# A change to a kernel

A Trainium2 kernel in raw Bass. Each change is traced through the code before it is run; then its result is given, and at the end why.

## The inputs

From the reference program:

~~~python
D_MODEL = 1024
BATCH = 1
SEQ = 256
DEPTH = 1
GRID_W = 64
CTX_LEN = 256
N_MIXERS = 2
A_HEADS = 4
A_DK = 128
A_DV = 256
N_DIR = 2
CHUNK = 64
D_FF = 2816
EPS = 1e-6
A_PROJ = 2 * A_HEADS * A_DK + A_HEADS * A_DV + D_MODEL + 2 * N_DIR * A_HEADS
N_A = sum(1 for i in range(DEPTH) if i % N_MIXERS == 0)
N_B = DEPTH - N_A
DEPTH_2 = 2
N_A_LAYERS = DEPTH_2 // 2
N_B_LAYERS = DEPTH_2 - N_A_LAYERS
N_SUBLAYERS = 3
GLA_HEADS = 4
GLA_DK = D_MODEL // 2 // GLA_HEADS
GLA_DV = D_MODEL // GLA_HEADS
GLA_GATE_RANK = 16
GLA_TAU = 16.0
GLA_CHUNK = 64
MLA_HEADS = 8
QK_NOPE = 128
QK_ROPE = 64
V_HEAD = 128
KV_LORA = 256
Q_LORA = 384
ROPE_THETA = 10000.0
Q_BLOCK = 128
MAX_POS_OFFSET = 1024
_drawn_inputs = setup_inputs
def setup_inputs(seed=0):
    out = dict(first_inputs(seed))
    for name, value in second_inputs(seed + 1).items():
        if name != "x":
            out[name + "_2"] = value
    return out
def setup_inputs(seed=0):
    import zlib
    import numpy as np
    out = dict(_drawn_inputs(seed))
    spreads = {}
    factors = {'g_ffn': 3.145,
     'a_head_gain': 5.197,
     'f_b_conv': 8.0,
     'kv_cond_b_2': 8.0,
     'mla_g_q_2': 3.983}
    for name, (base, spread) in spreads.items():
        noise = np.random.default_rng([zlib.crc32(name.encode()), seed]).standard_normal(out[name].shape)
        drawn = base * np.exp(spread * noise) if base else spread * noise
        out[name] = __import__('jax').numpy.asarray(drawn.astype(out[name].dtype))
    for name, factor in factors.items():
        out[name] = (out[name] * factor).astype(out[name].dtype)
    return out
~~~

## The kernel

This version passes the check below. Parts that the changes do not touch are left out, as marked.

~~~python
import concourse.bass as bass
from concourse import mybir
from contextlib import ExitStack
import numpy as np
D, SEQ, FF = 1024, 256, 2816
P = 128
DT = D // P
FT = FF // P
HEADS, DK, DV, CHUNK = 4, 128, 256, 64
MLA_HEADS, ROPE, Q_LORA = 8, 64, 384
EPS = 1e-6
TILES = 16
# ... lines 13 to 26 left out
FIRST_MODS = 16
# ... lines 28 to 38 left out
_names = [("g_mix", 8), ("g_ffn", 8), ("g_final", 8), ("gain", 8), ("cw0", FT), ("cw1", FT), ("cw2", FT),
          ("cb", FT), ("norm_g", 96), ("kv_g", 8), ("g_out", 2), ("b_gla", 4), ("g_kv", 2), ("g_q", 3),
# ... lines 41 to 52 left out
N_CONST = _at
def build(nc, w_stream, m_stream, w_gup, xT, ctxT, c_cols, c_row, c2_row, cols_d, const_d,
# ... lines 55 to 57 left out
    LN_EXP = "natural_log_exp_and_others"
    ctx = ExitStack()
    with ctx:
        def sb(name, shape, dt=f32):
            return ctx.enter_context(nc.sbuf_tensor(name, shape, dt))
        sems = {}
        def sem(name):
            if name not in sems:
                sems[name] = ctx.enter_context(nc.semaphore(name))
            return sems[name]
        raw = sb("raw", [P, RAW_SLOTS, CW])
        raw_at = nc.sbuf_base - RAW_SLOTS * CW * 4
        wlo = nc.alloc_sbuf_tensor_at("wlo", [P, RAW_SLOTS, CW], f32r, offset=raw_at)
# ... lines 71 to 103 stand in the diff
        mrow = at("mrow", 4, [4, FIRST_MODS * P])
        hid_hi = at("hid_hi", 8, [P, FT, SEQ], f32r)
        hid_lo = at("hid_lo", 8 + FT, [P, FT, SEQ], f32r)
        XF = at("XF", 36, [P, DT, SEQ])
        XC = at("XC", 44, [P, DT, SEQ])
        gfin = at("gfin", 0, [P, D])
        GU = at("GU", 0, [P, 2, 2, SEQ])
        XN = at("XN", 4, [P, D])
        khi = at("khi", 52, [P, DT, SEQ], f32r)
        klo = at("klo", 60, [P, DT, SEQ], f32r)
        OUT = at("OUT", 52, [P, DT, SEQ])
        thb = at("thb", 0, [P, HEADS, 2, SEQ])
        chi = at("chi", 8, [P, DT, SEQ], f32r)
        OS = at("OS", 8, [P, DT, SEQ])
        clo = at("clo", 16, [P, DT, SEQ], f32r)
        EF = [at("EF0", 54, [P, 2, 4, SEQ]), at("EF1", 16, [P, 2, 4, SEQ])]
        Q = at("Q", 24, [P, HEADS, SEQ])
        K = at("K", 28, [P, HEADS, 2 * SEQ])
        V = at("V", 36, [P, 4, D])
# ... lines 123 to 128 left out
        GV = at("GV", 24, [P, 2, D])
# ... lines 130 to 135 left out
        kut = [at("kut0", 51, [P, 2, P]), rd[:, 0].rearrange("p (a b) -> p a b", a=2)]
        KN = at("KN", 0, [P, MLA_HEADS, SEQ])
        VM = at("VM", 8, [P, 2, D])
# ... lines 139 to 150 left out
        gf = at("gf", 54, [36, 512])
# ... lines 152 to 158 left out
        mx = sb("mx", [P, 2, 2])
        sm = sb("sm", [P, 2, 2])
        banks = ctx.enter_context(nc.psum_tensor("bank", [P, 8, 512], f32))
        bank = [banks[:, b] for b in range(8)]
        block = ctx.enter_context(nc.Block())
# ... lines 164 to 166 left out
        def cst(name):
            a, w = CON[name]
            return con[:, a:a + w]
# ... lines 170 to 172 left out
        s_hi, s_lo, s_pe = sem("chunk_rounded"), sem("chunk_rest"), sem("chunk_used")
# ... lines 174 to 180 left out
        def act_split(act, c):
            if c >= N_CHUNKS:
                return
            act.wait_ge(s_raw[c % RAW_SLOTS], 16 * (c // RAW_SLOTS + 1))
            if c >= HI_SLOTS:
                act.wait_ge(s_pe, c - HI_SLOTS + 1)
            nc.scalar.activation(w_hi(c, 0, CW), raw[:, c % RAW_SLOTS], ACT.Copy).then_inc(s_hi, 1)
        def dve_split(dve, c):
            if c >= N_CHUNKS:
                return
            units_ahead[c] = units[0]
            dve.wait_ge(s_hi, c + 1)
            nc.vector.tensor_tensor(w_lo(c, 0, CW), raw[:, c % RAW_SLOTS], w_hi(c, 0, CW).bitcast(f32),
                                    ALU.subtract).then_inc(s_lo, 1)
# ... lines 195 to 201 left out
        def mm3w(out, c, w, hi, lo, start):
            wh, wl = w_hi(c, w, w + 512), w_lo(c, w, w + 512)
            mm(out, hi, wh, start)
            mm(out, hi, wl, False)
            return mm(out, lo, wh, False)
        def mm3p(out, c, k, hi, lo, start):
# ... lines 208 to 210 left out
            mm(out, hi, wh, start)
            mm(out, hi, wl, False)
            return mm(out, lo, wh, False)
# ... lines 214 to 218 left out
        def pe_pair(pe, c, bk, hi=hhi, lo=hlo, last=True, wait=None, between=None):
            pe.wait_ge(s_lo, c + 1)
            for m in range(2):
                if m and between:
                    between()
                for k in range(DT):
                    if m == 0 and wait is not None:
                        pe.wait_ge(s_h, wait + k + 1)
                    ins = mm3(bank[bk][:, m * SEQ:(m + 1) * SEQ], c, m * DT + k, hi[:, k], lo[:, k], k == 0)
            if last:
                ins.then_inc(s_pe, 1)
        def pe_first_chunks(pe, u0, parts):
            for k in range(DT):
                pe.wait_ge(s_h, u0 + k + 1)
                for c, b, tiles in parts:
                    for m in range(tiles):
                        ins = mm3(b[:, m * SEQ:(m + 1) * SEQ], c, m * DT + k, hhi[:, k], hlo[:, k],
                                  k == 0 and m == 0)
                    if k == DT - 1:
                        ins.then_inc(s_pe, 1)
        def pe_wide(pe, c, k0, outs, his, los):
            pe.wait_ge(s_lo, c + 1)
            for n, o in enumerate(outs):
# ... lines 242 to 247 left out
        def out_bank(t, h):
            return bank[2 * t + h][:]
# ... lines 250 to 254 left out
        def pe_out_chunk(pe, c, k0, hi, lo, first):
            for g in range(2):
                for t, h in GROUPS:
                    ins = mm3w(out_bank(t, h), c, g * D + h * 512, tok(hi, k0 + g, t), tok(lo, k0 + g, t),
                               first and g == 0)
            ins.then_inc(s_pe, 1)
        def pe_out_last(pe, chunks, k0, hi, lo, mid=None):
            for i, (t, h) in enumerate(GROUPS):
                for n, c in enumerate(chunks):
                    for g in range(2):
# ... lines 265 to 267 left out
                        ins = mm3w(out_bank(t, h), c, g * D + h * 512, tok(hi, k, t), tok(lo, k, t), False)
# ... lines 269 to 272 left out
        s_sq, s_stat, s_rstd, s_ln = sem("squares"), sem("mean_square"), sem("rstd"), sem("log_mean_square")
        NORMS = [8, 8] + [2] * 4 + [2] * 4 + [2] + [3]
        N_X1, N_CTX, N_LSTM, N_GHEAD, N_KVL, N_QL = 0, 1, 2, 6, 10, 11
        def sq(n):
            return SQF if n < N_KVL else SQL
        def act_squares(act, n, src, wait=None, table=True):
            if table:
                act.preload_act_table_set(LN_EXP)
            for j in range(NORMS[n]):
                if wait is not None:
                    act.wait_ge(*wait(j))
                if n and j == 0:
                    act.wait_ge(s_stat, n)
                nc.scalar.activation(sq(n)[:, j], src(j), ACT.Square).then_inc(s_sq, 1)
        def pe_stat(pe, n):
            before = sum(NORMS[:n])
            if n:
                pe.wait_ge(s_ln, n)
            for j in range(NORMS[n]):
                pe.wait_ge(s_sq, before + j + 1)
                ins = mm(bank[7][:, (n % 2) * SEQ:(n % 2 + 1) * SEQ], ones, sq(n)[:, j], j == 0)
            ins.then_inc(s_stat, 1)
        def act_rstd(act, n, dim):
# ... lines 296 to 298 left out
            nc.scalar.activation(lnt[:], bank[7][:, (n % 2) * SEQ:(n % 2 + 1) * SEQ], ACT.Ln, bias=eps[:, 0:1],
                                 scale=1.0 / dim).then_inc(s_ln, 1)
            act.wait_ge(s_ln, n + 1)
            nc.scalar.activation(rstd[:, n % 2], lnt[:], ACT.Exp, scale=-0.5).then_inc(s_rstd, 1)
        def rs(n):
            return rstd[:, n % 2]
# ... lines 305 to 318 left out
        for _name in ("x1", "ctx", "f0", "f1", "gla", "f2", "f3", "kv", "mla", "f4"):
            MODULATED[_name] = _n
            _n += 8 if _name in ("x1", "ctx") else 4 if _name == "kv" else 10
        def dve_modulate(dve, n, A, sh, stage, src, hi=hhi, lo=hlo):
            u0 = U[stage]
            dve.wait_ge(s_rstd, n + 1)
            for j in range(DT + 1):
                if j < DT:
                    if u0 or j >= 3:
                        dve.wait_ge(s_h, u0 + max(j - 2, 0))
                    nc.vector.scalar_tensor_tensor(out=T[:, j % 3], in0=src[:, j], scalar=A(j), in1=rs(n),
                                                   op0=ALU.mult, op1=ALU.mult).then_inc(s_t, 1)
                if j:
                    k = j - 1
                    dve.wait_ge(s_hhi, u0 + k + 1)
                    nc.vector.scalar_tensor_tensor(out=lo[:, k], in0=T[:, k % 3], scalar=sh(k),
                                                   in1=hi[:, k].bitcast(f32), op0=ALU.add,
                                                   op1=ALU.subtract).then_inc(s_h, 1)
        def act_modulate(act, sh, stage, hi=hhi):
            t0 = MODULATED[stage]
            for j in range(DT):
                act.wait_ge(s_t, t0 + j + 1)
                nc.scalar.activation(hi[:, j], T[:, j % 3], ACT.Identity, bias=sh(j)).then_inc(s_hhi, 1)
        U, _n = {}, 0
# ... lines 343 to 368 left out
        def xrow(t, h):
            return X[:, t, h * 512:(h + 1) * 512]
# ... lines 371 to 390 left out
        def act_row_rstd(act, n, src, wait, out=False, between=None):
            for h in range(2):
                act.wait_ge(*wait(h))
# ... lines 394 to 407 left out
        def act_boundary(act, stage):
            pre = NEXT[stage]
            act.preload_act_table_set(LN_EXP)
            for t in range(2):
# ... lines 412 to 426 left out
                else:
                    act.wait_ge(s_tpn, turned_from(None) + 8 * t + 8)
                    nc.scalar.activation(OUT[:, 4:8, t * P:(t + 1) * P], four(bank[(7, 5)[t]][:]),
                                         ACT.Copy).then_inc(s_fo, 1)
# ... lines 431 to 434 left out
        def act_scaled(act, name, t, b):
            m0, _, q = PRE[name]
            p0 = turned_from("f3" if name == "kv" else name)
            act.wait_ge(s_h, U[name] + 2 * t)
# ... lines 439 to 453 left out
        def dve_pre_split(dve, name, t, b):
            hi, lo = (khi, klo) if name == "kv" else (hhi, hlo)
            t0, u0 = MODULATED[name] + 2 * t, U[name] + 2 * t
            if b is not None:
                part = lambda buf: buf[:, 4 * b:4 * b + 4, t * P:(t + 1) * P]
                dve.wait_ge(s_t, t0 + b + 1)
                nc.vector.tensor_copy(part(hi), TX[:, 4 * b:4 * b + 4]).then_inc(s_hhi, 1)
# ... lines 461 to 463 left out
            else:
                for j in range(DT + 1):
                    if j < DT:
                        dve.wait_ge(s_t, t0 + j + 1)
                        nc.vector.tensor_copy(tok(hi, j, 1), TX[:, j]).then_inc(s_hhi, 1)
# ... lines 469 to 487 left out
        def dve_update(dve, stage, t):
            x0 = XU[stage] + (4 if stage == "f0" else 2) * t
            for h in range(2):
                dve.wait_ge(s_tw, twc[0] - 1 + h)
                if stage in PLAIN:
                    nc.vector.tensor_tensor(xrow(t, h), xrow(t, h), TW[:, h], ALU.add).then_inc(s_xu, 1)
                else:
                    n = rn("post", stage, t)
                    dve.wait_ge(s_rr, n + 1)
                    nc.vector.scalar_tensor_tensor(out=xrow(t, h), in0=TW[:, h], scalar=rr[:, n:n + 1],
                                                   in1=xrow(t, h), op0=ALU.mult, op1=ALU.add).then_inc(s_xu, 1)
# ... lines 499 to 537 left out
        def act_gate_row(act, stage, banks):
# ... lines 539 to 542 left out
            for h in range(2):
                nc.scalar.activation(crow[:, h * 512:(h + 1) * 512], bank[banks[h]][:], ACT.Copy).then_inc(s_crow, 1)
        COND_UNITS = M_COND[0] - FIRST_MODS
        def dve_mod_unit(dve, u):
            dve.wait_ge(s_mod[u % 2], 16 * (u // 2 + 1))
            if u == COND_UNITS:
                dve.wait_ge(s_cb, 2)
# ... lines 550 to 553 left out
        def mods(dve, n):
            for _ in range(n):
                dve_mod_unit(dve, units[0])
                units[0] += 1
# ... lines 558 to 587 left out
        def mcol(a):
            return lambda j: mod[:, a + j:a + j + 1]
        def cq(q):
            return lambda j: coef[:, q, j:j + 1]
# ... lines 592 to 599 left out
        def pe_ffn(pe, f):
            c0, name = C_FFN[f], f"f{f}"
            pe.wait_ge(s_lo, c0 + 2)
            for t in range(2):
                for k in range(DT):
                    pe.wait_ge(s_h, U[name] + (2 + k + 1 if t else k // 4 + 1))
                    ins = mm3p(bank[4 + t][:], c0, k, tok(hhi, k, t), tok(hlo, k, t), k == 0)
# ... lines 607 to 612 left out
            def turn():
# ... lines 614 to 616 left out
                for n in range(2):
                    for m in range(2):
                        for t in range(2):
                            ins = nc.tensor.transpose(up_bank(n)[:, m * SEQ + t * P:m * SEQ + (t + 1) * P],
                                                      TW[:, t, n * SEQ + m * P:n * SEQ + (m + 1) * P], ident)
                ins.then_inc(s_ft, 1)
            for t in range(2, FT):
                pe.wait_ge(s_lo, c0 + t + 1)
# ... lines 625 to 634 left out
                for m in range(2):
                    if t == 2 and m:
                        pe.wait_ge(s_ub, 2 * f + 2)
                    for k in range(DT):
                        ins = mm2(bank[up_pair(t) + m][:], c0 + t, m * DT + k, hh[:, k], k == 0)
                ins.then_inc(s_pe, 1)
            pe.wait_ge(s_add, ADDS * (f + 1) - 1)
            if f == 3:
                pe.wait_ge(s_h, U["kv"] + 4)
            last = FT // 2 - 2
            for d in range(last):
                pe.wait_ge(s_lo, c0 + FT + d + 1)
# ... lines 647 to 654 left out
            pe.wait_ge(s_lo, c0 + FT + last + 2)
# ... lines 656 to 663 left out
        def conv_columns(t):
            return [cols[:, COL[n][0] + t:COL[n][0] + t + 1] for n in ("cw0", "cw1", "cw2", "cb")]
        def act_ffn(act, f, rows=lambda t: None, after=()):
            c0, after = C_FFN[f], dict(after)
            act_split(act, c0 + 2)
            act.wait_ge(s_fill, f + 1)
            nc.scalar.activation(TW[:, 0], bank[4][:], ACT.Copy).then_inc(s_ub, 1)
# ... lines 671 to 673 left out
            act_split(act, c0 + 3)
            act.wait_ge(s_pe, c0 + 2)
            nc.scalar.activation(TW[:, 1], bank[5][:], ACT.Copy).then_inc(s_ub, 1)
# ... lines 677 to 679 left out
            for t in range(FT):
# ... lines 681 to 683 left out
                else:
# ... lines 685 to 688 left out
                    nc.scalar.activation(GU[:, t % 2], banks[:, b:b + 2, SEQ:], ACT.Copy).then_inc(s_part, 1)
                    act_split(act, c0 + t + 3)
                    act.wait_ge(s_add, ADDS * f + t - 1)
                if f == 0:
                    w = conv_columns(t)
                    nc.scalar.activation(CG, gate, ACT.Identity, bias=w[3], scale=w[1]).then_inc(s_cstep, 1)
                    act.wait_ge(s_conv, t + 1)
                    gate = CG
                nc.scalar.activation(SG[:, t % 3], gate, ACT.Silu).then_inc(s_silu, 1)
                if t == 1:
                    act_split(act, c0 + t + 3)
                act.wait_ge(s_prod, FT * f + t + 1)
                nc.scalar.activation(hid_hi[:, t], T[:, t % 3], ACT.Copy).then_inc(s_hidhi, 1)
                rows(t)
            for d in range(FT // 2 - 1):
                act_split(act, c0 + FT + d + 3)
                if d == 2:
                    act_gate_row(act, f"f{f}", (4, 5))
                if d == 3 and f == 0:
                    act.wait_ge(s_gft, 1)
                    for h in range(2):
                        nc.scalar.activation(gfin[:, h * 512:(h + 1) * 512], bank[6 + h][:], ACT.Copy)\
# ... lines 711 to 716 left out
        def dve_ffn(dve, f, after_up=lambda t: None, after=()):
            c0, after = C_FFN[f], dict(after)
            def rest(t):
                dve.wait_ge(s_hidhi, FT * f + t + 1)
                nc.vector.tensor_tensor(hid_lo[:, t], T[:, t % 3], hid_hi[:, t].bitcast(f32),
                                        ALU.subtract).then_inc(s_hid, 1)
            for t in range(FT):
                for c in (2, 3) if t == 0 else () if t == 1 else (t + 2,):
                    dve_split(dve, c0 + c)
# ... lines 726 to 730 left out
                else:
# ... lines 732 to 735 left out
                    mods(dve, min(UP_UNITS[f][t], 1))
                if f == 0:
# ... lines 738 to 741 left out
                    nc.vector.scalar_tensor_tensor(out=CG[:, 64:256], in0=gate[:, 0:192], scalar=w[0], in1=CG[:, 64:256],
                                                   op0=ALU.mult, op1=ALU.add).then_inc(s_cstep, 1)
                    dve.wait_ge(s_cstep, 2 * t + 2)
                    nc.vector.scalar_tensor_tensor(out=CG[:, 0:192], in0=gate[:, 64:256], scalar=w[2], in1=CG[:, 0:192],
# ... lines 746 to 749 left out
                if t == 0:
                    dve.wait_ge(s_h, U["kv"] + 4 if f == 3 else U[f"f{f}"] + 10)
# ... lines 752 to 755 left out
                nc.vector.tensor_tensor(T[:, t % 3], SG[:, t % 3], value, ALU.mult).then_inc(s_prod, 1)
                mods(dve, UP_UNITS[f][t] if t < 2 else max(UP_UNITS[f][t] - 1, 0))
                after_up(t)
            rest(FT - 1)
            for d in range(FT // 2):
                dve_split(dve, c0 + FT + d + 2)
                mods(dve, DOWN_UNITS[f][d])
                if d in after:
                    after[d]()
        s_in = [sem(f"inputs_loaded{j}") for j in range(8)]
# ... lines 766 to 769 left out
        s_mrow, s_mT, s_mm0 = sem("first_mods_rows"), sem("first_mods_columns"), sem("first_mods_read")
        s_xt, s_xc = sem("x_tokens_transposed"), sem("x_tokens_copied")
        s_cb = sem("c_rows_silu")
        s_eps = sem("eps_set")
        s_qk, s_vb = sem("qk_bank_read"), sem("v_bank_read")
# ... lines 775 to 785 left out
            return bank[(6, 4)[h % 2]]
        def pe_lstm(pe):
            c = C_LSTM
            pe.wait_ge(s_c4, 1)
            for k in range(DT):
                pe.wait_ge(s_lo, k + 1)
                for g in range(4):
                    mm(bank[g][:], c4[:, k], w_hi(k, g * 512, (g + 1) * 512), k == 0)
                    ins = mm(bank[g][:], c4[:, k], w_lo(k, g * 512, (g + 1) * 512), False)
                ins.then_inc(s_pe, 1)
# ... lines 796 to 802 stand in the diff
            ins.then_inc(s_mT, 1)
            for t in range(2):
                for j in range(DT):
                    ins = nc.tensor.transpose(out_bank(t, j // 4)[:, (j % 4) * P:(j % 4 + 1) * P],
# ... lines 807 to 814 stand in the diff
                for k in range(DT):
                    if n == 0:
# ... lines 817 to 828 stand in the diff
            def values(j):
                pe_wide(pe, c + 5 + j, 4 * (j % 2), [bank[b + 4 * (j // 2)][:] for b in range(4)], his, los)
            pe.wait_ge(s_xc, 4)
            values(0)
            values(1)
            pe.wait_ge(s_qk, 6)
            values(2)
            def rows(h):
                if h:
                    pe.wait_ge(s_e, EXPS * h - 1)
# ... lines 839 to 843 left out
            def scores(h):
                if h:
                    pe.wait_ge(s_p, 2 * h)
                for st in range(4):
                    ins = mm(bank[st // 2][:, (st % 2) * SEQ:(st % 2 + 1) * SEQ], K[:, h, st * P:(st + 1) * P],
                             Q[:, h], True)
                ins.then_inc(s_s, 1)
            def denominators(h):
                for n, d in enumerate((1, 0)):
# ... lines 853 to 867 left out
            def output_gate(j):
                if j:
                    pe.wait_ge(s_os, j)
                pe_pair(pe, c + 9 + j, 4)
            def out_chunk(j):
                pe.wait_ge(s_lo, c + 14 + j)
                pe.wait_ge(s_h, U["lstm_y"] + 2 * j + 2)
                if j < 3:
                    pe_out_chunk(pe, c + 13 + j, 2 * j, hhi, hlo, j == 0)
                else:
                    pe_out_last(pe, (c + 16,), 6, hhi, hlo)
            pe.wait_ge(s_in[5], 16)
# ... lines 880 to 900 left out
            for h in range(HEADS):
# ... lines 902 to 910 left out
                pe_stat(pe, N_LSTM + h)
            pe.wait_ge(s_ad, HEADS)
            pe.wait_ge(s_y, 2 * HEADS - 2)
            pe_gate_row(pe, "lstm", (5, 6))
            out_chunk(2)
            out_chunk(3)
        def act_lstm(act):
            c = C_LSTM
            act.wait_ge(s_in[0], 16)
            nc.scalar.activation(scol[:], ccol[:], ACT.Silu).then_inc(s_scol, 1)
            act.wait_ge(s_scol, 1)
# ... lines 922 to 952 stand in the diff
                    nc.scalar.activation(V[:, b, half * 512:(half + 1) * 512], bank[b + 4 * half][:], ACT.Copy)\
                        .then_inc(s_vb, 1)
            for j in range(9):
                if j > 1:
                    act_split(act, c + j + 2)
                if j == 6:
                    values_read(0)
                if j == 4:
                    act.wait_ge(s_gr, 1)
                    alink(act, nc.scalar.activation(ga[:], gf[:], ACT.Abs))
# ... lines 963 to 967 left out
            def decay(h, d):
                e, b = EF[h % 2], bank[2 + d]
                if d:
                    act.wait_ge(s_bc, h + 1)
                    nc.scalar.activation(thb[:, h, 0], bank[2][:, SEQ:], ACT.Copy).then_inc(s_th, 1)
                    act.wait_ge(s_arg, 4 * h + 2)
                    nc.scalar.activation(thb[:, h, 1], b[:, SEQ:], ACT.Copy).then_inc(s_th, 1)
# ... lines 975 to 980 left out
                for st in range(2):
                    nc.scalar.activation(e[:, d, st], b[:, 0:SEQ], ACT.Exp,
                                         bias=uc[:, st, 32 * d + h:32 * d + h + 1]).then_inc(s_e, 1)
                nc.scalar.activation(e[:, d, 2:4], e[:, d, 2:4], ACT.Exp).then_inc(s_e, 1)
            def gate_read(j):
                act_split(act, c + 9 + j + 2)
                act.wait_ge(s_pe, c + 9 + j + 1)
                nc.scalar.activation(flat(OS[:, 2 * j:2 * j + 2]), bank[4][:], ACT.Copy).then_inc(s_os, 1)
            def magnitudes(h):
# ... lines 990 to 992 left out
                nc.scalar.activation(flat(rd[:]), bank[5][:], ACT.Abs).then_inc(s_ad, 1)
            def round_head(h):
                for j in (2 * h, 2 * h + 1):
                    act.wait_ge(s_y, j + 1)
                    nc.scalar.activation(hhi[:, j], T[:, j % 2], ACT.Copy).then_inc(s_hhi, 1)
# ... lines 998 to 1011 left out
            for h in range(HEADS):
                if 1 <= h < HEADS - 1:
                    magnitudes(h + 1)
                if h:
                    round_head(h - 1)
                    act_split(act, c + 14 + h)
                if h + 2 < HEADS:
                    decay(h + 2, 1)
                act_squares(act, N_LSTM + h, lambda j: head_bank(h)[:, j * SEQ:(j + 1) * SEQ],
# ... lines 1021 to 1026 left out
            round_head(HEADS - 1)
            act_split(act, c + 18)
        def dve_lstm(dve):
            c = C_LSTM
            nc.vector.memset(eps[:], EPS)
            nc.vector.memset(c4[:].bitcast(f32), 0.0).then_inc(s_eps, 1)
            nc.vector.memset(gi[:], 0.0)
            nc.vector.memset(ut[:], 0.0)
            nc.vector.memset(mt[:], 0.0)
            nc.vector.memset(th[:], 0.0)
# ... lines 1037 to 1047 stand in the diff
                                    bank[4][:, 0:4 * FIRST_MODS].rearrange("p (m t) -> p m t", t=2), AX.X, ALU.add)\
                .then_inc(s_mm0, 1)
            dve.wait_ge(s_mm0, 1)
            pm = CG[:, 0:2 * FIRST_MODS].rearrange("p (m t) -> p t m", t=2)
            nc.vector.tensor_tensor(modc[:], pm[:, 1], cols[:, 0:FIRST_MODS], ALU.add)
            link(dve, nc.vector.tensor_tensor(mod[:, 0:FIRST_MODS], pm[:, 0], cols[:, 0:FIRST_MODS], ALU.add))
# ... lines 1054 to 1073 stand in the diff
            nc.vector.tensor_copy(gi[0:4], g_all[0:4])
            nc.vector.tensor_copy(two(gi[32:36]), two(g_all[32:36])[:, :, ::-1])
            nc.vector.tensor_copy(gf[0:4], g_all[64:68])
            nc.vector.tensor_copy(two(gf[32:36]), two(g_all[96:100])[:, :, ::-1]).then_inc(s_gr, 1)
            mods(dve, 2)
            for j in range(2):
                dve_split(dve, c + 3 + j + 2)
                dve.wait_ge(s_pe, c + 3 + j + 1)
                for n in range(2):
                    a = 2 + 2 * j + n
                    nc.vector.tensor_scalar(K[:, 2 * j:2 * j + 2, (1 - n) * SEQ:(2 - n) * SEQ],
                                            bank[4 + a % 3][:].rearrange("p (m t) -> p m t", m=2),
                                            DK ** -0.5, None, ALU.mult).then_inc(s_qk, 1)
                mods(dve, 2)
            dve.wait_ge(s_ga, 1)
            link(dve, nc.vector.scalar_tensor_tensor(out=gf[:], in0=gf[:], scalar=0.0, in1=ga[:], op0=ALU.min,
                                                     op1=ALU.subtract))
            link(dve, nc.vector.tensor_tensor_scan(g_all[0:36], ones[0:36, 0:1].to_broadcast([36, 512]), gf[:], 0.0,
                                                   ALU.mult, ALU.add))
            link(dve, nc.vector.tensor_tensor(gi[:], gi[:], g_all[0:36], ALU.subtract))
            link(dve, nc.vector.tensor_tensor_scan(gf[:], gi[:], gi[:], 0.0, ALU.max, ALU.max))
            nc.vector.tensor_tensor(ga[:], gf[:], g_all[0:36], ALU.add).then_inc(s_gr, 1)
            nc.vector.tensor_copy(ut[0:4], gi[0:4])
            nc.vector.tensor_copy(two(ut[32:36]), two(gi[32:36])[:, :, ::-1])
            nc.vector.tensor_scalar(mt[0:4], gf[0:4, SEQ:], -1.0, None, ALU.mult)
            nc.vector.tensor_scalar(mt[32:36], gf[32:36, SEQ:][:, ::-1], -1.0, None, ALU.mult)
            mods(dve, 2)
            dve_split(dve, c + 7)
            mods(dve, 2)
            dve_split(dve, c + 8)
# ... lines 1104 to 1106 left out
            mods(dve, 2)
# ... lines 1108 to 1113 left out
            mods(dve, 2)
            dve_split(dve, c + 9)
            dve.wait_ge(s_uT, 1)
            nc.vector.tensor_copy(flat(uc[:]), bank[1][:, 0:144]).then_inc(s_uc, 1)
            mods(dve, 2)
            dve_split(dve, c + 10)
            dve.wait_ge(s_uc, 1)
            madd = cst("madd").rearrange("p (d s t) -> p d s t", d=2, s=2)
            def exponents(h):
                e = EF[h % 2]
                dve.wait_ge(s_bc, h + 1)
                for d in (1, 0):
# ... lines 1126 to 1129 left out
                    for st in range(2):
                        nc.vector.scalar_tensor_tensor(out=e[:, d, 2 + st], in0=bank[2 + d][:, 0:SEQ],
                                                       scalar=uc[:, 2 + st, 32 * d + h:32 * d + h + 1],
                                                       in1=madd[:, d, st], op0=ALU.add, op1=ALU.add)\
                            .then_inc(s_arg, 1)
            def weighted(h):
                dve.wait_ge(s_s, h + 1)
                for n, d in enumerate((1, 0)):
                    dve.wait_ge(s_e, EXPS * h + 3 * (n + 1))
                    for b in range(2):
                        e = flat(EF[h % 2][:, d, 2 * b:2 * b + 2])
                        ins = nc.vector.tensor_tensor(e, e, bank[b][:], ALU.mult)
                    ins.then_inc(s_p, 1)
            def normalise(h):
                e = EF[h % 2]
                dve.wait_ge(s_ad, h + 1)
                link(dve, nc.vector.tensor_tensor(flat(rd[:]), flat(rd[:]), flat(thb[:, h]), ALU.max))
                link(dve, nc.vector.reciprocal(flat(rd[:]), flat(rd[:])))
                for d in range(2):
                    ins = nc.vector.tensor_tensor(e[:, d], e[:, d], rd[:, d:d + 1].to_broadcast([P, 4, SEQ]),
# ... lines 1150 to 1152 left out
            def finish_head(h):
                dve.wait_ge(s_rstd, N_LSTM + h + 1)
                dve.wait_ge(s_sg, 1)
                dve.wait_ge(s_h, U["lstm_y"] + 2 * h)
                for v in range(2):
                    ins = nc.vector.scalar_tensor_tensor(out=T[:, v], in0=head_bank(h)[:, v * SEQ:(v + 1) * SEQ],
# ... lines 1159 to 1161 left out
                for v in range(2):
                    nc.vector.tensor_tensor(T[:, v], T[:, v], OS[:, 2 * h + v], ALU.mult).then_inc(s_y, 1)
                for v in range(2):
                    j = 2 * h + v
                    dve.wait_ge(s_hhi, U["lstm_y"] + j + 1)
                    nc.vector.tensor_tensor(hlo[:, j], T[:, v], hhi[:, j].bitcast(f32), ALU.subtract)\
                        .then_inc(s_h, 1)
            dve.wait_ge(s_in[5], 16)
            exponents(0)
            mods(dve, 2)
            dve_gate_coef(dve, "lstm")
            values_read(1)
            dve_split(dve, c + 11)
            weighted(0)
            mods(dve, 1)
            exponents(1)
            dve_split(dve, c + 12)
            weighted(1)
            for h in range(HEADS):
                normalise(h)
                if h == 0:
                    dve_split(dve, c + 13)
                    dve_split(dve, c + 14)
                else:
                    finish_head(h - 1)
                    if h > 1:
                        dve_split(dve, c + 14 + h)
                if h + 2 < HEADS:
                    exponents(h + 2)
                    if h == 1:
                        dve_split(dve, c + 15)
                    else:
                        mods(dve, 2)
                    weighted(h + 2)
                elif h == 2:
                    mods(dve, 2)
            mods(dve, 1)
# ... lines 1199 to 1201 left out
            dve_split(dve, c + 18)
        def pe_swiglu(pe, f):
            pe_ffn(pe, f)
        def act_swiglu(act, f):
            stage = f"f{f}"
            def rows(t):
                if f == 3 and t == 1:
                    act.dma_start(CG.bitcast(i32), pos_d.partition_broadcast(P)).then_inc(s_pos, 16)
# ... lines 1210 to 1245 left out
        def pe_gla(pe):
            c = C_GLA
            pe.wait_ge(s_lo, c + 2)
            for t in range(2):
                for k in range(DT):
                    pe.wait_ge(s_h, U["gla"] + (2 + k + 1 if t else k // 4 + 1))
                    ins = mm3w(bank[4 + t][:], c + k // 4, (k % 4) * 512, tok(hhi, k, t), tok(hlo, k, t), k == 0)
# ... lines 1253 to 1258 left out
            pe.wait_ge(s_lo, c + 3)
            for k in range(DT):
                ins = mm3(bank[6][:, 0:SEQ], c + 2, k, hhi[:, k], hlo[:, k], k == 0)
            ins.then_inc(s_pe, 1)
            pe_pair(pe, c + 3, 7)
# ... lines 1264 to 1270 left out
            pe_pair(pe, c + 4, 6)
            pe.wait_ge(s_gb, 2)
            pe_pair(pe, c + 5, 7)
            pe.wait_ge(s_zr, 2)
            pe_pair(pe, c + 6, 4)
            his = [lambda k, t=t: tok(hhi, k, t) for t in range(2)]
            los = [lambda k, t=t: tok(hlo, k, t) for t in range(2)]
            for j in range(2):
                pe_wide(pe, c + 7 + j, 4 * j, [bank[2][:], bank[3][:]], his, los)
            def gate(j):
                if j >= 2:
                    pe.wait_ge(s_r, j - 1)
                pe_pair(pe, c + 9 + j, (6, 4)[j % 2])
# ... lines 1284 to 1316 left out
            def out_chunk(j):
                pe.wait_ge(s_lo, c + 14 + j)
                pe.wait_ge(s_h, U["gla_y"] + 2 * j + 2)
# ... lines 1320 to 1354 left out
        flat = lambda x: x.rearrange("p a b -> p (a b)")
        def act_gla(act):
# ... lines 1357 to 1361 left out
            nc.scalar.activation(GV[:, 0, 0:512], bank[4][:], ACT.Copy).then_inc(s_gvb, 1)
            act_split(act, c + 3)
            act.wait_ge(s_pe, c + 2)
            nc.scalar.activation(GV[:, 1, 0:512], bank[5][:], ACT.Copy).then_inc(s_gvb, 1)
# ... lines 1366 to 1384 left out
            def keys_read(h):
# ... lines 1386 to 1388 left out
                nc.scalar.activation(flat(kut[h % 2][:]), bank[1][:, 0:SEQ], ACT.Copy).then_inc(s_kut, 1)
            def gate_read(j):
                act.wait_ge(s_pe, c + 9 + j + 1)
                nc.scalar.activation(flat(SR[:, 2 * j:2 * j + 2]), bank[(6, 4)[j % 2]][:], ACT.Silu).then_inc(s_r, 1)
# ... lines 1393 to 1395 left out
            def round_head(h):
                for j in (2 * h, 2 * h + 1):
                    act.wait_ge(s_y, 2 * HEADS + j + 1)
                    nc.scalar.activation(hhi[:, j], T[:, j % 2], ACT.Copy).then_inc(s_hhi, 1)
# ... lines 1400 to 1422 left out
        def dve_gla(dve):
# ... lines 1424 to 1427 left out
            def read(j):
# ... lines 1429 to 1435 left out
                else:
                    nc.vector.tensor_copy(flat(GK[:, 2 * j - 6:2 * j - 4]), bank[(7, 4)[j - 3]][:]).then_inc(s_gb, 1)
# ... lines 1438 to 1456 left out
            nc.vector.tensor_tensor(flat(GQ[:]), flat(GQ[:]), flat(EB[:]), ALU.mult).then_inc(s_qkd, 1)
            link(dve, nc.vector.tensor_tensor(flat(GKU[:]), flat(GK[:]), flat(LA[:]), ALU.mult))
            nc.vector.tensor_tensor(flat(GK[:]), flat(GK[:]), flat(EN[:]), ALU.mult).then_inc(s_qkd, 1)
# ... lines 1460 to 1484 left out
            def finish_head(h):
                dve.wait_ge(s_rstd, N_GHEAD + h + 1)
                dve.wait_ge(s_r, 4)
                dve.wait_ge(s_h, U["gla_y"] + 2 * h)
# ... lines 1489 to 1493 left out
                for v in range(2):
                    nc.vector.tensor_tensor(T[:, v], T[:, v], SR[:, 2 * h + v], ALU.mult).then_inc(s_y, 1)
                for v in range(2):
                    j = 2 * h + v
                    dve.wait_ge(s_hhi, U["gla_y"] + j + 1)
# ... lines 1499 to 1535 left out
        def act_latent(act, l0, n, hi=lhi):
            for j in range(n):
                act.wait_ge(s_lt, l0 + j + 1)
                nc.scalar.activation(hi[:, j], T[:, j], ACT.Copy).then_inc(s_lhi, 1)
        def dve_latent(dve, l0, n, norm, g, srcs, hi=lhi, lo=llo):
# ... lines 1541 to 1544 left out
            for j in range(n):
                dve.wait_ge(s_lhi, l0 + j + 1)
                nc.vector.tensor_tensor(lo[:, j], T[:, j], hi[:, j].bitcast(f32), ALU.subtract).then_inc(s_l, 1)
# ... lines 1548 to 1558 left out
        def act_cos_sin(act):
            act.wait_ge(s_ang, 1)
            nc.scalar.activation(rd[:], SG[:, 0:2], ACT.Sin).then_inc(s_cs, 1)
# ... lines 1562 to 1591 left out
        def pe_kv(pe):
# ... lines 1593 to 1596 left out
            pe.wait_ge(s_h, U["mla"] + 10)
            pe_pair(pe, DQ, 2)
            pe.wait_ge(s_lo, DQ_UQ + 1)
# ... lines 1600 to 1617 left out
        def act_kv(act):
# ... lines 1619 to 1627 left out
            for b in (1, 3):
                nc.scalar.activation(flat(KN[:, 2 * b:2 * b + 2]), bank[KEY_BANKS[b]][:], ACT.Copy).then_inc(s_kn, 1)
# ... lines 1630 to 1633 left out
            for t, half, b in VALUE_BANKS[1::2]:
                nc.scalar.activation(VM[:, t, half * 512:(half + 1) * 512], bank[b][:], ACT.Copy).then_inc(s_vm, 1)
        def dve_kv(dve):
# ... lines 1637 to 1644 left out
            dve_split(dve, DQ_UQ)
# ... lines 1646 to 1651 left out
            for b in (0, 2):
                nc.vector.tensor_copy(flat(KN[:, 2 * b:2 * b + 2]), bank[KEY_BANKS[b]][:]).then_inc(s_kn, 1)
            dve_latent(dve, 2, 3, N_QL, "g_q", (*halves(2), halves(3)[0]), qhi, qlo)
            dve_split(dve, UQ1)
# ... lines 1656 to 1660 left out
        def pe_mla(pe):
# ... lines 1662 to 1665 left out
            for j, s0, count in ((DQ_UQ, 8, 2), (UQ1, 0, 5), (UQ2, 0, 5)):
                pe.wait_ge(s_lo, j + 1)
# ... lines 1668 to 1696 left out
            def values(h):
                pe.wait_ge(s_ptr, h + 1)
                pe.wait_ge(s_qn, h % 4 + 1)
                if h >= 4:
                    pe.wait_ge(s_h, U["mla_y"] + h - 3)
# ... lines 1702 to 1716 left out
            pe.wait_ge(s_h, U["mla_y"] + MLA_HEADS)
            for j in range(4):
                pe.wait_ge(s_lo, c + 1 + j)
                if j < 3:
                    pe_out_chunk(pe, c + j, 2 * j, hhi, hlo, j == 0)
                else:
                    pe_out_last(pe, (c + 3,), 6, hhi, hlo)
            pe_pre(pe, "f4", 0)
        def act_mla(act):
            c = C_MLA_OUT
            act_split(act, UQ2)
            for b in range(4):
                if b < 2:
                    act_split(act, c + b)
                act.wait_ge(s_pe, (UQ2 if b else UQ1) + 1)
                nc.scalar.activation(flat(QN[:, 2 * b:2 * b + 2]), bank[QUERY_BANKS[b]][:], ACT.Copy).then_inc(s_qn, 1)
            def round_head(h):
                act.wait_ge(s_pv, h + 1)
                nc.scalar.activation(hhi[:, h], mla_out(h), ACT.Copy).then_inc(s_hhi, 1)
# ... lines 1736 to 1743 left out
            for h in range(MLA_HEADS):
# ... lines 1745 to 1749 left out
                nc.scalar.activation(PT[:, h % 2], bank[6][:, 0:3 * P], ACT.Copy).then_inc(s_ptr, 1)
# ... lines 1751 to 1755 left out
            for j in range(2, 6):
                act_split(act, c + j)
            act_boundary(act, "mla")
        def dve_mla(dve):
            c = C_MLA_OUT
            dve_split(dve, UQ2)
            dve.wait_ge(s_pe, UQ1 + 1)
            dve_rope(dve, QR[:, 0], QR[:, 1], *[bank[b][:].rearrange("p (g t) -> p g t", g=2) for b in (6, 7)], s_qr)
            for j in range(2):
                dve_split(dve, c + j)
# ... lines 1766 to 1778 left out
            def rest_head(h):
                dve.wait_ge(s_hhi, U["mla_y"] + h + 1)
                nc.vector.tensor_tensor(hlo[:, h], mla_out(h), hhi[:, h].bitcast(f32), ALU.subtract).then_inc(s_h, 1)
# ... lines 1782 to 1795 left out
            mods(dve, 2)
            for j in range(2, 6):
                dve_split(dve, c + j)
# ... lines 1799 to 1832 left out
        def _(act):
# ... lines 1834 to 1836 left out
            nc.scalar.activation(cb2, cb2, ACT.Silu).then_inc(s_cb, 1)
# ... lines 1838 to 1846 left out
        def _(sp):
            sp.dma_start(ccol[:], c_cols).then_inc(s_in[0], 16)
# ... lines 1849 to 1851 left out
                    if u >= 2:
                        sp.wait_ge(s_mused, u - 1)
                    sp.dma_start(mring[:, u % 2], m_stream[u]).then_inc(s_mod[u % 2], 16)
                    unit[0] = u + 1
            def chunks(a, b):
                for c in range(a, b):
                    if c >= RAW_SLOTS:
                        sp.wait_ge(s_pe, c - RAW_SLOTS + 1)
                    sp.dma_start(raw[:, c % RAW_SLOTS], w_stream[STREAM[c]]).then_inc(s_raw[c % RAW_SLOTS], 16)
                    rows(units_ahead[c - 2] + 2 if c > DT + 3 else 0)
# ... lines 1862 to 1871 stand in the diff
            for t in range(2):
                for b in range(2):
                    sp.wait_ge(s_fo, 2 * t + 2)
                    sp.dma_start(out_d[:, 4 * b:4 * b + 4, t * P:(t + 1) * P],
                                 OUT[:, 4 * b:4 * b + 4, t * P:(t + 1) * P]).then_inc(s_out, 16)
# ... lines 1877 to 1883 stand in the diff
def _feature_cols(a):
    import numpy as np
    return np.asarray(a).reshape(-1, P).T
def _tiles(w):
    k, m = w.shape
    return w.reshape(k // P, P, m // P, P).transpose(1, 2, 0, 3)
def _by_output(w):
    return _tiles(w).reshape(P, -1, CW).transpose(1, 0, 2)
def _by_input(w):
    return _tiles(w).transpose(0, 2, 1, 3).reshape(P, -1, CW).transpose(1, 0, 2)
# ... lines 1894 to 1905 left out
def _constants():
    import numpy as np
    con = np.zeros((P, N_CONST), np.float32)
    def put(name, a):
        at, w = CON[name]
        con[:a.shape[0], at:at + w] = a.reshape(a.shape[0], -1)
# ... lines 1912 to 1930 left out
    return con
def kernel(**inputs):
# ... lines 1933 to 1938 left out
    wg = np.zeros((D, P), np.float32)
    b_gate = np.zeros((P, 1), np.float32)
    for n, row in enumerate((0, 32, 64, 96)):
# ... lines 1942 to 1954 left out
    stream = [w_mod[:, :FIRST_MODS * P].reshape(DT, P, CW), _by_output(w_in[:, :512]),
# ... lines 1956 to 1963 left out
              kv_b[:, :, 1].reshape(2, P, D).transpose(1, 0, 2).reshape(1, P, CW),
# ... lines 1965 to 1970 left out
    rows = np.concatenate([w_mod[:, FIRST_MODS * P:].T, v["cond_w_2"][0].T, v["kv_cond_w_2"].T, v["cond_w_2"][1].T])
# ... lines 1972 to 1980 left out
    data = {
        "w_stream": w_stream, "m_stream": rows.reshape(-1, P, D), "w_gup": v["gla_w_gate_up_2"][0],
        "xT": features(v["x"]), "ctxT": features(v["ctx"]),
        "c_cols": np.stack([_feature_cols(v["c"]), _feature_cols(v["c_ctx"])], axis=2),
        "c_row": v["c"].reshape(D), "c2_row": v["c_2"].reshape(D), "cols_d": cols, "const_d": _constants(),
# ... lines 1986 to 1997 left out
    return np.ascontiguousarray(np.asarray(y).transpose(2, 1, 0)).reshape(1, SEQ, D)
~~~

## The check

Each version is built for the chip and then run in the instruction-level simulator with its race detector on. The run must end, and the outputs must be finite and agree with the reference within bounds. A version can fail by a data race, a semaphore race, a deadlock, NaN or inf, wrong values, a read of memory that it has not written, or a refusal by the build. The simulator fills memory that was never written with NaN and refuses most reads of bytes that still belong to an earlier tile.

## Change 1, to the kernel above

~~~diff
--- before.py
+++ after.py
@@ -71,33 +71,33 @@
         whi = sb("whi", [P, HI_SLOTS, CW], f32r)
         mring = sb("mring", [P, 2, D])
         X = sb("X", [P, 2, D])
+        hh = sb("hh", [P, DT, 2, SEQ], f32r)
+        hhi, hlo = hh[:, :, 0], hh[:, :, 1]
+        con = sb("con", [P, N_CONST])
+        cb = sb("cb", [P, D])
+        T = sb("T", [P, 4, SEQ])
+        TX = T[:].rearrange("p a (b c) -> p (a b) c", b=2)
+        SGC = sb("SGC", [P, 4, SEQ])
+        SG, CG = SGC[:, 0:3], SGC[:, 3]
+        TW = SGC[:].rearrange("p (a b) c -> p a (b c)", a=2)
+        rd = sb("rd", [P, 2, SEQ])
+        lnt = sb("lnt", [P, SEQ])
+        rstd = sb("rstd", [P, 2, SEQ])
+        junk = rstd[:].rearrange("p a b -> p (a b)")
+        arena = sb("arena", [P, 68 * 256])
+        base = nc.sbuf_base - 68 * 1024
+        uc = sb("uc", [P, 4, 36])
         ss = sb("ss", [P, len(ROW_NORMS), 2])
         uu = sb("uu", [P, len(ROW_NORMS)])
         rl = sb("rl", [P, len(ROW_NORMS)])
         rr = sb("rr", [P, len(ROW_NORMS)])
-        hh = sb("hh", [P, DT, 2, SEQ], f32r)
-        hhi, hlo = hh[:, :, 0], hh[:, :, 1]
-        cb = sb("cb", [P, D])
         cols = sb("cols", [P, N_COLS])
-        con = sb("con", [P, N_CONST])
         mod = sb("mod", [P, N_MOD])
         modc = sb("modc", [P, FIRST_MODS])
         ccol = sb("ccol", [P, DT, 2])
         scol = sb("scol", [P, DT, 2])
         coef = sb("coef", [P, 16, DT])
         eps = sb("eps", [P, 1])
-        lnt = sb("lnt", [P, SEQ])
-        rstd = sb("rstd", [P, 2, SEQ])
-        junk = rstd[:].rearrange("p a b -> p (a b)")
-        T = sb("T", [P, 4, SEQ])
-        TX = T[:].rearrange("p a (b c) -> p (a b) c", b=2)
-        SGC = sb("SGC", [P, 4, SEQ])
-        SG, CG = SGC[:, 0:3], SGC[:, 3]
-        TW = SGC[:].rearrange("p (a b) c -> p a (b c)", a=2)
-        rd = sb("rd", [P, 2, SEQ])
-        uc = sb("uc", [P, 4, 36])
-        arena = sb("arena", [P, 68 * 256])
-        base = nc.sbuf_base - 68 * 1024
         def at(name, kb, shape, dt=f32):
             return nc.alloc_sbuf_tensor_at(name, shape, dt, offset=base + int(kb * 1024))
         c4 = at("c4", 0, [P, DT, P], f32r)
@@ -796,7 +796,6 @@
                 if k == 4:
                     pe.wait_ge(s_in[1], 32)
                     pe_stat(pe, N_X1)
-            pe_stat(pe, N_CTX)
             pe.wait_ge(s_mrow, 4)
             for m in range(FIRST_MODS):
                 ins = nc.tensor.transpose(bank[4][:, 4 * m:4 * m + 4], mrow[:, m * P:(m + 1) * P], ident[0:4, 0:4])
@@ -807,8 +806,15 @@
                                               XF[:, j, t * P:(t + 1) * P], ident)
             ins.then_inc(s_xt, 1)
             pe.wait_ge(s_mm0, 1)
-            for j in range(2):
-                pe_pair(pe, c + j, 4 + j, wait=U["x1"] if j == 0 else None)
+            pe.wait_ge(s_lo, c + 2)
+            pe_first_chunks(pe, U["x1"], [(c, bank[4], 2), (c + 1, bank[5], 2)])
+            pe_stat(pe, N_CTX)
+            def keys(j, n):
+                a = 2 + 2 * j + n
+                if a >= 3:
+                    pe.wait_ge(s_qk, a - 2)
+                pe_pair(pe, c + 3 + j, 4 + a % 3, *(((hhi, hlo), (chi, clo))[n]), n == 1)
+            keys(0, 0)
             pe.wait_ge(s_lo, c + 3)
             pe.wait_ge(s_ln, 2)
             for n, hi, lo in ((1, hhi, hlo), (0, chi, clo)):
@@ -817,12 +823,9 @@
                         pe.wait_ge(s_h, U["ctx"] + k + 1)
                     ins = mm3(bank[7][:, n * SEQ:(n + 1) * SEQ], c + 2, k, hi[:, k], lo[:, k], k == 0)
             ins.then_inc(s_pe, 1)
-            for j in range(2):
-                for n, (hi, lo) in enumerate(((hhi, hlo), (chi, clo))):
-                    a = 2 + 2 * j + n
-                    if a >= 3:
-                        pe.wait_ge(s_qk, a - 2)
-                    pe_pair(pe, c + 3 + j, 4 + a % 3, hi, lo, n == 1)
+            keys(0, 1)
+            keys(1, 0)
+            keys(1, 1)
             tiles = [(chi, clo, 0), (chi, clo, 1), (hhi, hlo, 0), (hhi, hlo, 1)]
             his = [lambda k, b=b, t=t: b[:, k, t * P:(t + 1) * P] for b, _, t in tiles]
             los = [lambda k, b=b, t=t: b[:, k, t * P:(t + 1) * P] for _, b, t in tiles]
@@ -922,31 +925,31 @@
             act.wait_ge(s_eps, 1)
             for n in range(2):
                 nc.scalar.activation(c4[:, :, 2 * n:2 * n + 1], scol[:, :, n:n + 1], ACT.Copy).then_inc(s_c4h, 1)
-            act_split(act, 0)
-            act_split(act, 1)
-            act_split(act, 2)
-            act_squares(act, N_X1, lambda j: XF[:, j], lambda j: (s_in[3], 16))
-            for j in range(3, 7):
+            for j in range(4):
                 act_split(act, j)
+            act_squares(act, N_X1, lambda j: XF[:, j], lambda j: (s_in[3], 16), False)
+            act_split(act, 4)
+            act_split(act, 5)
+            act.wait_ge(s_in[4], 16)
+            nc.scalar.activation(cb[:], cb[:], ACT.Silu).then_inc(s_cb, 1)
+            act_split(act, 6)
+            act_split(act, 7)
+            act.preload_act_table_set(LN_EXP)
             act_rstd(act, N_X1, D)
-            act_split(act, 7)
+            act_split(act, c)
+            act_split(act, c + 1)
+            act.wait_ge(s_pe, 8)
+            for g in range(4):
+                nc.scalar.activation(mrow[:, g * 512:(g + 1) * 512], bank[g][0:4], ACT.Copy).then_inc(s_mrow, 1)
+            act_modulate(act, mcol(0), "x1")
+            act_split(act, c + 2)
             act_squares(act, N_CTX, lambda j: XC[:, j], lambda j: (s_in[2], 16), False)
-            act_split(act, c)
-            act.wait_ge(s_pe, 8)
-            for g in range(2):
-                nc.scalar.activation(mrow[:, g * 512:(g + 1) * 512], bank[g][0:4], ACT.Copy).then_inc(s_mrow, 1)
+            act_split(act, c + 3)
             act_rstd(act, N_CTX, D)
-            act_modulate(act, mcol(0), "x1")
-            act_split(act, c + 1)
-            act_split(act, c + 2)
             act_modulate(act, lambda j: modc[:, j:j + 1], "ctx", chi)
             act.wait_ge(s_xt, 1)
             for t in range(2):
                 nc.scalar.activation(xrow(t, 1), out_bank(t, 1), ACT.Copy).then_inc(s_xc, 1)
-            act_split(act, c + 3)
-            act.wait_ge(s_in[4], 16)
-            nc.scalar.activation(cb[:], cb[:], ACT.Silu).then_inc(s_cb, 1)
-            act.preload_act_table_set(LN_EXP)
             def values_read(half):
                 act.wait_ge(s_pe, c + 7 + 2 * half)
                 for b in (1, 3):
@@ -1037,11 +1040,8 @@
             dve.wait_ge(s_c4h, 2)
             nc.vector.tensor_tensor(c4[:, :, 1:4:2], scol[:], c4[:, :, 0:4:2].bitcast(f32), ALU.subtract)\
                 .then_inc(s_c4, 1)
-            for j in range(9):
+            for j in range(c + 2):
                 dve_split(dve, j)
-            dve.wait_ge(s_pe, DT)
-            for g in range(2, 4):
-                nc.vector.tensor_copy(mrow[:, g * 512:(g + 1) * 512], bank[g][0:4]).then_inc(s_mrow, 1)
             dve.wait_ge(s_in[1], 32)
             dve.wait_ge(s_mT, 1)
             nc.vector.tensor_reduce(CG[:, 0:2 * FIRST_MODS],
@@ -1054,20 +1054,19 @@
             dve_coef_pre(dve, 1, 8, col("g_mix", 0, 8))
             dve_modulate(dve, N_X1, cq(1), mcol(0), "x1", XF)
             dve_coef_pre(dve, 0, 8, col("g_mix", 0, 8), modc)
-            dve_split(dve, c + 1)
             dve_split(dve, c + 2)
-            dve_modulate(dve, N_CTX, cq(0), lambda j: modc[:, j:j + 1], "ctx", XC, chi, clo)
-            dve.wait_ge(s_xt, 1)
-            for t in range(2):
-                nc.vector.tensor_copy(xrow(t, 0), out_bank(t, 0)).then_inc(s_xc, 1)
-            nc.vector.memset(gf[:], 0.0)
-            dve.wait_ge(s_cb, 1)
-            two = lambda x: x.rearrange("p (a b) -> p a b", a=2)
             dve_split(dve, c + 3)
             for j in range(2):
                 dve.wait_ge(s_pe, c + j + 1)
                 nc.vector.tensor_copy(flat(Q[:, 2 * j:2 * j + 2]), bank[4 + j][:]).then_inc(s_qk, 1)
-                mods(dve, 2)
+            dve_modulate(dve, N_CTX, cq(0), lambda j: modc[:, j:j + 1], "ctx", XC, chi, clo)
+            nc.vector.memset(gf[:], 0.0)
+            dve.wait_ge(s_xt, 1)
+            for t in range(2):
+                nc.vector.tensor_copy(xrow(t, 0), out_bank(t, 0)).then_inc(s_xc, 1)
+            two = lambda x: x.rearrange("p (a b) -> p a b", a=2)
+            dve.wait_ge(s_cb, 1)
+            mods(dve, 4)
             dve_split(dve, c + 4)
             dve.wait_ge(s_pe, c + 3)
             link(dve, nc.vector.tensor_scalar(g_all[:], bank[7][:], col("b_gate"), None, ALU.add))
@@ -1862,10 +1861,11 @@
             chunks(0, 4)
             sp.dma_start(XF[:], xT).then_inc(s_in[3], 16)
             sp.dma_start(con[:, 0:2 * P], const_d[:, 0:2 * P]).then_inc(s_in[1], 16)
-            chunks(4, 5)
+            chunks(4, 6)
             sp.dma_start(cols[:], cols_d).then_inc(s_in[1], 16)
+            chunks(6, 8)
             sp.dma_start(XC[:], ctxT).then_inc(s_in[2], 16)
-            chunks(5, 12)
+            chunks(8, 12)
             sp.dma_start(con[:, 2 * P:], const_d[:, 2 * P:]).then_inc(s_in[5], 16)
             chunks(12, N_CHUNKS)
             rows(N_UNITS)
@@ -1877,7 +1877,7 @@
             sp.wait_ge(s_out, 64)
         @block.gpsimd
         def _(pool):
-            pool.wait_ge(s_lo, 6)
+            pool.wait_ge(s_lo, 3)
             pool.dma_start(cb[:], c_row.partition_broadcast(P)).then_inc(s_in[4], 16)
             pool.wait_ge(s_bc, HEADS)
             pool.dma_start(cb2, c2_row.partition_broadcast(P)).then_inc(s_c2, 16)
~~~

### Trace

1. The diff, in order.
 - Allocation: `hh`, `con`, `cb`, `T`, `SGC`, `rd`, `lnt`, `rstd`, `arena` now precede `uc`, `ss`..`rr`, `cols`, `mod`, `eps` and the other small tensors. Shapes are unchanged.
 - PE: `pe_stat(pe, N_CTX)` moves later. Two `pe_pair` calls become `pe_first_chunks` on banks 4 and 5. `keys(0, 0)` (bank 6) moves ahead of the gate product (bank 7).
 - ACT: splits, squares, the `cb` Silu, the table preload, `mrow` copies and modulations are reordered. ACT takes all four `mrow` quarters.
 - DVE: splits 0..c+1 come first, the `mrow` copies go, the Q copies precede the ctx modulation, and `mods` becomes one call of 4.
 - SP: `cols` and `XC` load later. Pool waits `s_lo` 3 instead of 6.

2. Layout. `base = nc.sbuf_base - 68 * 1024` still directly follows `arena`, whose size is 68*256*4 = 69632 bytes. The offset therefore names the arena's start. Later `sb` calls move `nc.sbuf_base`, but `at` uses the saved `base`. The same tensors exist, so there is no growth. `hhi`, `TX`, `TW` and `junk` are built after their parents. This closes.

3. Chunk numbering. `for j in range(c + 2)` replaces `range(9)` plus `dve_split(dve, c + 1)`, and `act.wait_ge(s_pe, 8)` ends the eight modulation chunks, so c = 8. DVE splits run 0..9, then 10, 11, then 12 (`c + 4`): none missing, none twice. ACT splits run 0..3, 4, 5, 6, 7, 8, 9, 10, 11, then `c + j + 2` from j = 2, which is 12. Both are in order, as `s_hi` and `s_lo` need.

4. Order of `s_pe`. After the modulation chunks it is 8. `pe_first_chunks` adds 1 for chunk 8 and 1 for chunk 9 at k = 7, giving 10. `keys(0, 0)` passes `last` = False and adds nothing. The gate product on chunk 10 gives 11, `keys(0, 1)` gives 12, `keys(1, 1)` gives 13. Each value still means that chunks 0..value-1 are consumed. DVE's Q waits (9, 10), gate wait (11) and K waits (12, 13) match.

5. Accumulation in `pe_first_chunks`. Banks 4 and 5 each hold two groups interleaved over k. Would a second start flag drop a partial sum? The flag is `k == 0 and m == 0`, so one start per bank. The Trainium skill (PSUM) says `first_mm` clears the bits of the whole 2 KiB bank on the written quadrants, and a matmul without it overwrites where the bit is clear. At k = 0, m = 1 the columns 256..511 are clear, so `mm3`'s first product overwrites; later ones add. The stale bits from the `mrow` transposes in columns 0..63 are cleared too. The tile index `m * DT + k` equals that in `pe_pair`. Correct.

6. Operands of those matmuls. `pe.wait_ge(s_lo, c + 2)` covers chunks 8 and 9. `pe.wait_ge(s_h, u0 + k + 1)` covers `hhi[:, k]`, since DVE increments `s_h` only after waiting `s_hhi`. Bank 4's earlier reader is the DVE reduce, closed by `pe.wait_ge(s_mm0, 1)`.

7. `mrow`. ACT copies banks 0..3 after `s_pe` 8 and raises `s_mrow` to 4; PE waits 4 before transposing, and then overwrites banks 0..3 with the x transposes. The removed DVE copies carried `dve.wait_ge(dve's s_pe, DT)`; DVE's next read is bank 4, behind `s_mT`, so that wait is not missed. `mrow` at 4..12 KiB overlaps `chi` at 8; the ctx modulation follows `s_mm0` through `s_t`, after PE has read `mrow`.

8. Bank 7. `pe_stat(N_X1)` writes half 0, and ACT reads it. `pe_stat(N_CTX)` waits `s_ln` 1 before half 1. The gate product waits `s_ln` 2, still present before it. Bank 6 in `keys(0, 0)` has no earlier printed user; a = 3 goes to bank 4 after `s_qk` 1, a = 4 to bank 5 after 2, a = 5 to bank 6 after 3. These are exactly the reads of Q0, Q1 and the first K.

9. Deadlock at the start. ACT waits `s_in[4]` after splits 0..5; Pool needs `s_lo` 3, which needs only `s_hi` 3. PE at k = 4 has `s_pe` 5 and waits `s_in[1]` 32; SP issues chunks 4 and 5 before `cols`, and chunk 5 needs `s_pe` 6 - RAW_SLOTS, already met. Squares for x1 precede `act_split(4)` and need only XF. No cycle.

10. Deadlock over weight slots. RAW_SLOTS and HI_SLOTS are left out. PE needs chunks 8 and 9 both split at `s_pe` 8, so two slots; `keys(0, 0)` needs 10 and 11 split at `s_pe` 10, also two. `pe_gla` already waits `s_lo` c + 2 before using chunk c, which needs two. ACT's split 9 before its `s_pe` 8 wait needs `s_pe` 10 - HI_SLOTS, at most 8. Split 11 needs at most `s_pe` 10, reached without anything from ACT after it: the last x1 modulation precedes.

11. Middle of the chain. PE's ctx stat needs squares, which ACT issues before split 11. `act_rstd(N_CTX)` needs that stat, which PE issues before `keys(0, 0)`. DVE waits split 11, then `s_pe` 9 and 10, then `s_rstd` 2. ACT's ctx modulation pairs with it through `s_t` and `s_hhi`. PE's gate waits `s_h` for ctx. Acyclic.

12. `mods(dve, 4)` before split 12. `units_ahead[10]` = `units_ahead[11]` = 0 and `units_ahead[12]` = 4. Units 0 and 1 follow chunk 12, units 2 and 3 follow chunk 14, which needs `s_pe` 15 - RAW_SLOTS. PE can reach 12 meanwhile, since ctx and both Q reads are already done. The old order also needed four units before split 12, with the same ceiling of 12, so the requirement has not grown. `cb` is ready by `s_cb` 1.

13. Activation tables. x1 squares now run without the preload, after a Silu. The Trainium skill (ScalarE) lists cheap functions as filler in every set and says a back-end pass puts a load before each activation that needs one. The preload stands before `act_rstd(N_X1)`, after the `cb` Silu. Closed.

14. Early Q copy. Q occupies 24..28 KiB and is now written while ctx squares may be in SQF; formerly `pe_stat(N_CTX)` preceded the Q products. Does SQF overlap Q? Its line is left out. Printed neighbours of Q in this phase are `chi` 8..16, `clo` 16..24, K 28..36, XF 36..44, XC 44..52: none overlap. `gf` at 54 is cleared only after the ctx modulation, both before and after, while `gi`, `ut`, `mt` are cleared at the start; that fits an 8 KiB SQF near 52 but does not prove it. The printed lines show no clash.

15. Remaining reuse. T is guarded by `s_h` 8 at ctx j = 0. V over XF and XC waits `s_pe` c + 7, which needs gate and K products after the ctx `s_h`; the XF transposes are earlier on PE. `values(0)` on banks 0..3 waits `s_xc` 4. `con` and `cols` reads still wait `s_in[1]` 32, and XC squares wait `s_in[2]`.

16. Weighing. No printed access is unordered, and no count disagrees. The riskiest new accesses are the interleaved groups in banks 4 and 5, closed by `k == 0 and m == 0`, and the early Q write, whose only open partner is the unprinted place of SQF. The forecast is a pass.

Verdict before the run: it passes the check (chance of passing: 84 in 100).

### Result

The version passed the check. It also gave the right result on a Trainium2 chip.

## Why change 1 passed

A near version failed with a data race:

~~~text
RaceCondition: Single-core race (core 0)
WRITE(gf_101) without proper synchronization with prior op READ(SQF_99) which is PE instruction #203, but this WRITE is only synchronized with PE instructions through #88.
Prior Instruction I-347 :  PE Matmult wait:S[squares]>=11 out=[dt.float32@bank_set+3840:[[4096, 128], [1, 256]]] in=[dt.float32@SQF_99_set+512:[[2048, 128], [1, 256]], dt.float32@con_set+128:[[3200, 128], [1, 128]]] start_tensor_calc=False stop_tensor_calc=True tile_size=(128, 128) tile_position=(0, 0) 
Current Instruction I-10694 : DVE Memset out=[dt.float32@gf_101_set:[[512, 36], [1, 512]]] mode=Const constant=0 
~~~

From that version to this one:

~~~diff
--- before.py
+++ after.py
@@ -1057,9 +1057,9 @@
             dve_split(dve, c + 2)
             dve_split(dve, c + 3)
-            nc.vector.memset(gf[:], 0.0)
             for j in range(2):
                 dve.wait_ge(s_pe, c + j + 1)
                 nc.vector.tensor_copy(flat(Q[:, 2 * j:2 * j + 2]), bank[4 + j][:]).then_inc(s_qk, 1)
             dve_modulate(dve, N_CTX, cq(0), lambda j: modc[:, j:j + 1], "ctx", XC, chi, clo)
+            nc.vector.memset(gf[:], 0.0)
             dve.wait_ge(s_xt, 1)
             for t in range(2):
~~~

The easiest place to break is `nc.vector.memset(gf[:], 0.0)`, because `gf` lies in bytes of `SQF`, the squares that `pe_stat(pe, N_CTX)` reads.

The message shows this. The prior Matmult waits `squares>=11`, which is 8 x1 squares plus the third ctx square. It reads `SQF` from element 512 and writes bank 7's second half (3840 = 7*512 + 256).

The change delays that stat until after `pe_first_chunks`. The near version cleared `gf` before the Q waits, when DVE was ordered only with PE instructions through #88, while the read is #203. The Q waits, `s_pe` 9 and 10, would not cover it either, since both increments precede the stat.

In the passing version the memset follows `dve_modulate(dve, N_CTX, ...)`, whose first wait is `dve.wait_ge(s_rstd, n + 1)`, here 2. That value comes after the stat's last matmul raises `s_stat`, ACT's Ln raises `s_ln`, and ACT's Exp raises `s_rstd`. The kernel before the change had the same protection.

The deciding rule, from the message and the code, is that a write to aliased bytes that another engine has read needs a wait reached only after that engine's last read of them.

Banks 4 and 5 are safe too: `k == 0 and m == 0` gives each one start, as the PSUM skill page requires.

The trace in hindsight. The forecast was right. Steps 5, 8 and 14 carried most weight. Step 14 saw that `gf` at 54 is cleared only after the ctx modulation, and inferred an 8 KiB `SQF` near 52. The message fits: a row of 2048 floats, with the third square touching `gf`. It did not say that `s_rstd` 2 orders the clear, though step 11 lists that wait, and step 16 named the unprinted place of `SQF` only as the open partner of the Q write, not of the clear.

Steps 9, 10, 12 and 14 leaned on left-out `RAW_SLOTS`, `HI_SLOTS` or the place of `SQF`. The pass settles the slot doubt and the Q overlap for this build.

To carry over. When a reduction's reads are moved later on one engine, check every write by another engine to buffers aliased with its input, and find a wait that can be met only after the last of those reads.
